# A change to a kernel

A Trainium2 kernel in Tile. Each change is traced through the code before it is run; then its result is given, and at the end why.

## The inputs

From the reference program:

~~~python
D_MODEL = 1024
BATCH = 1
SEQ = 1024
DEPTH = 1
N_META = 16
GRID_W = 64
M_HEADS = 4
M_DV = 256
M_DK = 128
M_INNER = M_HEADS * M_DV
M_CONV = 3
M_CHUNK = 64
NA_HEADS = 8
NA_DH = 64
NA_INNER = NA_HEADS * NA_DH
NA_WIN_H_MAX = 8
NA_WIN_W = 16
NA_SEG_W = NA_WIN_W
NA_REGION_W = 2 * NA_WIN_W
N_BRANCH = 2
D_FF = 4 * D_MODEL
EPS = 1e-6
NEG_LOG_GATE = -1e9
OFF_MX = 0
OFF_MO = OFF_MX + M_INNER
OFF_MG = OFF_MO + M_INNER
OFF_Q = OFF_MG + 4 * M_HEADS
OFF_K = OFF_Q + NA_INNER
OFF_V = OFF_K + NA_INNER
OFF_G = OFF_V + NA_INNER
D_IN_PROJ = OFF_G + N_BRANCH * D_MODEL
kernel_name = "hybrid_mlstm_natten_block"
_first_inputs = setup_inputs
_narrow_inputs = setup_inputs
~~~

The reference program's inputs, by name, type and shape:

~~~text
x: float32 [1, 1024, 1024]
meta_tokens: float32 [16, 1024]
norm1_g: float32 [1024]
w_in: float32 [1024, 5648]
mlstm_conv_w: float32 [3, 1, 1024]
mlstm_conv_b: float32 [1024]
mlstm_wq: float32 [4, 256, 128]
mlstm_wk: float32 [4, 256, 128]
mlstm_gate_b: float32 [4, 4]
mlstm_norm_g: float32 [4, 256]
mlstm_skip: float32 [1024]
na_q_norm_g: float32 [64]
na_k_norm_g: float32 [64]
na_rpb: float32 [8, 15, 31]
na_meta_bias: float32 [8, 16]
w_branch_a: float32 [1024, 1024]
w_branch_b: float32 [512, 1024]
w_out: float32 [1024, 1024]
norm2_g: float32 [1024]
w_ff1: float32 [1024, 4096]
w_ff2: float32 [4096, 1024]
~~~

## The kernel

This version passes the check below.

~~~python
from collections import deque
from contextlib import ExitStack
import numpy as np
import concourse.bass as bass
import concourse.tile as tile
from concourse import mybir
F32 = mybir.dt.float32
F32R = mybir.dt.float32r
AF = mybir.ActivationFunctionType
OP = mybir.AluOpType
PSUM = bass.MemoryType.PSUM
DRAM = bass.MemoryType.DRAM
D = 1024
S = 1024
NM = 16
L = S + NM
KC = 8
EPS = 1e-6
BIG = 1e30
NB3 = ((0, 352), (352, 352), (704, 336))
NB2 = ((NM, 512), (NM + 512, 512))
REG0 = (0, 8, 24, 32)
NSLOT = 46
C_G1, C_G2, C_CW, C_CB, C_NG, C_SK, C_GQ, C_GK, C_GB, NCOL = 0, 8, 16, 40, 48, 56, 64, 65, 66, 67
K_ID, K_ON, K_MF, K_MB, K_CM, NCON = 0, 128, 256, 384, 512, 544
class Filler:
    def __init__(self):
        self.jobs = deque()
        self.done = set()
        self.debt = 0.0
    def add(self, name, gen):
        self.jobs.append((name, gen))
    def _step(self):
        name, gen = self.jobs[0]
        try:
            return next(gen)
        except StopIteration:
            self.jobs.popleft()
            self.done.add(name)
            return 0.0
    def fill(self, us):
        self.debt += us
        while self.debt > 0 and self.jobs:
            self.debt -= self._step()
        if not self.jobs:
            self.debt = 0.0
    def need(self, name):
        while name not in self.done:
            self._step()
        self.debt = min(self.debt, 0.0)
class Weights:
    def __init__(self, nc, slot, raw, ahead):
        self.nc, self.slot, self.raw, self.ahead = nc, slot, raw, ahead
        self.srcs = []
        self.raws = {}
        self.parts = {}
        self.n_dma = 0
        self.n_split = 0
    def add(self, src, n):
        self.srcs.append((src, n))
        return len(self.srcs) - 1
    def load_to(self, i):
        while self.n_dma <= min(i, len(self.srcs) - 1):
            src, n = self.srcs[self.n_dma]
            t = self.raw(f"wr{self.n_dma}")
            dst = t[:, 0:n * src.shape[-1]]
            if n > 1:
                dst = dst.rearrange("p (a b) -> p a b", a=n)
            self.nc.sync.dma_start(dst, src)
            self.raws[self.n_dma] = (t, n * src.shape[-1])
            self.n_dma += 1
    def split_to(self, i):
        while self.n_split <= min(i, len(self.srcs) - 1):
            j = self.n_split
            self.load_to(j + self.ahead)
            t, w = self.raws.pop(j)
            h = self.slot(f"wh{j}", F32R)
            l = self.slot(f"wl{j}", F32R)
            self.nc.scalar.copy(h[:, 0:w], t[:, 0:w])
            self.nc.gpsimd.tensor_sub(l[:, 0:w], t[:, 0:w], h[:, 0:w].bitcast(F32))
            self.parts[j] = (h, l)
            self.n_split += 1
    def get(self, i, ahead=1):
        self.split_to(i + ahead)
        return self.parts.pop(i)
def build(tc, A, taps=None):
    nc = tc.nc
    taps = taps or {}
    V, SC, GP, PE = nc.vector, nc.scalar, nc.gpsimd, nc.tensor
    dma = nc.sync.dma_start
    ctx = ExitStack()
    def tap(name, ap):
        if name in taps:
            dma(taps[name], ap)
    cp = ctx.enter_context(tc.tile_pool(name="const", bufs=1))
    sp = ctx.enter_context(tc.tile_pool(name="slots", bufs=NSLOT))
    psg = ctx.enter_context(tc.tile_pool(name="psg", bufs=2, space=PSUM))
    psx = ctx.enter_context(tc.tile_pool(name="psx", bufs=6, space=PSUM))
    dp = ctx.enter_context(tc.tile_pool(name="scratch", bufs=1, space=DRAM))
    qp = ctx.enter_context(tc.tile_pool(name="tiny", bufs=8))
    def slot(name, dt=F32):
        return sp.tile([128, L], dt, name=name, tag="S")
    def bank(name="x"):
        return psx.tile([128, 512], F32, name=name, tag="x")
    def gbank(name="g"):
        return psg.tile([128, 512], F32, name=name, tag="g")
    def tiny(n=1, name="tn"):
        return qp.tile([128, 8], F32, name=name, tag="tiny")[:, 0:n]
    def mm3(out, ah, al, bh, bl, first, last):
        PE.matmul(out, ah, bh, start=first, stop=False)
        PE.matmul(out, ah, bl, start=False, stop=False)
        PE.matmul(out, al, bh, start=False, stop=last)
    cols = cp.tile([128, NCOL], F32, name="cols")
    con = cp.tile([128, NCON], F32, name="con")
    xt = [slot(f"x{t}") for t in range(8)]
    xmeta = slot("xmeta")
    dma(xt[0][:, 0:D], A["x"][0:128, :])
    dma(con, A["con"])
    dma(cols, A["cols"])
    for t in range(1, 8):
        dma(xt[t][:, 0:D], A["x"][t * 128:(t + 1) * 128, :])
    dma(xmeta[0:NM, 0:D], A["meta"])
    ident = con[:, K_ID:K_ID + 128]
    ones_blk = con[:, K_ON:K_ON + 128]
    eps_t = cp.tile([128, 1], F32, name="eps")
    V.memset(eps_t, EPS)
    def col(i):
        return cols[:, i:i + 1]
    F = Filler()
    W = Weights(nc, slot, slot, 1)
    def wcol(src, c0, kc, width=128):
        return W.add(src[:, c0:c0 + width].rearrange("(k p) c -> p k c", p=128), kc)
    def wrow(src, r0):
        return W.add(src[r0:r0 + 128, :], 1)
    def rstd(out, ss, n, p=128):
        m = ss.shape[-1]
        v = tiny(m, "rv")[0:p]
        a = tiny(m, "ra")[0:p]
        r = tiny(m, "rr")[0:p]
        V.tensor_scalar(v, ss, 1.0 / n, EPS, OP.mult, OP.add)
        SC.activation(a, v, AF.Sqrt)
        V.reciprocal(r, a)
        V.tensor_tensor(a, r, r, OP.mult)
        V.tensor_tensor(a, a, v, OP.mult)
        V.tensor_scalar(a, a, -0.5, 1.5, OP.mult, OP.add)
        V.tensor_tensor(out, r, a, OP.mult)
    w_in = A["w_in"]
    OFF_MO, OFF_MG, OFF_Q, OFF_K, OFF_V, OFF_G = 1024, 2048, 2064, 2576, 3088, 3600
    w_mx, w_mo, w_q, w_k, w_v = {}, {}, {}, {}, {}
    for j in (0, 1):
        w_mx[j] = wcol(w_in, j * 128, KC)
    for u in range(4):
        for j in (2 * u, 2 * u + 1):
            w_mo[j] = wcol(w_in, OFF_MO + j * 128, KC)
        if u < 3:
            for j in (2 * u + 2, 2 * u + 3):
                w_mx[j] = wcol(w_in, j * 128, KC)
    for u in range(4):
        w_q[u] = wcol(w_in, OFF_Q + u * 128, KC)
        w_k[u] = wcol(w_in, OFF_K + u * 128, KC)
        w_v[u] = wcol(w_in, OFF_V + u * 128, KC)
    w_gb = [wcol(w_in, OFF_G + D + j * 128, KC) for j in range(8)]
    w_b = [wcol(A["w_b"], j * 128, 4) for j in range(8)]
    w_ga = [wcol(w_in, OFF_G + j * 128, KC) for j in range(8)]
    w_a = [wcol(A["w_a"], j * 128, KC) for j in range(8)]
    w_o = [wrow(A["w_out"], k * 128) for k in range(8)]
    w_1, w_2 = {}, {}
    for f in range(5):
        w_1[f] = wcol(A["w_ff1"], f * 128, KC)
        if f > 0:
            w_2[f - 1] = wrow(A["w_ff2"], (f - 1) * 128)
    for g in range(1, 8):
        for f in range(4 * g + 1, 4 * g + 5):
            if f < 32:
                w_1[f] = wcol(A["w_ff1"], f * 128, KC)
            w_2[f - 1] = wrow(A["w_ff2"], (f - 1) * 128)
    W.load_to(1)
    wg_raw = slot("wg_raw")
    dma(wg_raw[:, 0:128].rearrange("p (k c) -> p k c", k=KC),
        w_in[:, OFF_MG:OFF_MG + 16].rearrange("(k p) c -> p k c", p=128))
    xh = [slot(f"xh{k}", F32R) for k in range(KC)]
    xl = [slot(f"xl{k}", F32R) for k in range(KC)]
    ss = cp.tile([128, 16], F32, name="ss1")
    rs = cp.tile([128, 16], F32, name="rs1")
    junk = slot("junk")
    for t in range(8):
        SC.activation(junk[:, 0:D], xt[t][:, 0:D], AF.Square, accum_out=ss[:, t:t + 1])
        rstd(rs[:, t:t + 1], ss[:, t:t + 1], D)
        V.tensor_scalar(xt[t][:, 0:D], xt[t][:, 0:D], rs[:, t:t + 1], None, OP.mult)
        if t == 3:
            SC.activation(junk[0:NM, 0:D], xmeta[0:NM, 0:D], AF.Square, accum_out=ss[0:NM, 8:9])
            rstd(rs[0:NM, 8:9], ss[0:NM, 8:9], D, NM)
            V.tensor_scalar(xmeta[0:NM, 0:D], xmeta[0:NM, 0:D], rs[0:NM, 8:9], None, OP.mult)
            pm = bank("pm")
            for k in range(KC):
                PE.transpose(pm[:, k * NM:(k + 1) * NM], xmeta[0:NM, k * 128:(k + 1) * 128], ident[0:NM, 0:NM])
            for k in range(KC):
                SC.activation(xh[k][:, 0:NM], pm[:, k * NM:(k + 1) * NM], AF.Copy, scale=col(C_G1 + k))
                V.scalar_tensor_tensor(xl[k][:, 0:NM], pm[:, k * NM:(k + 1) * NM], col(C_G1 + k),
                                       xh[k][:, 0:NM].bitcast(F32), OP.mult, OP.subtract)
        if t % 4 == 3:
            n0 = NM + (t // 4) * 512
            for k in range(KC):
                pt = bank("pt")
                for i in range(4):
                    PE.transpose(pt[:, i * 128:(i + 1) * 128], xt[t - 3 + i][:, k * 128:(k + 1) * 128], ident)
                SC.activation(xh[k][:, n0:n0 + 512], pt, AF.Copy, scale=col(C_G1 + k))
                V.scalar_tensor_tensor(xl[k][:, n0:n0 + 512], pt, col(C_G1 + k),
                                       xh[k][:, n0:n0 + 512].bitcast(F32), OP.mult, OP.subtract)
    def gemm_in(wi, blocks, evac, ks=KC, act=(xh, xl), off=0):
        wh, wl = W.get(wi)
        for b, (n0, n) in enumerate(blocks):
            ps = gbank()
            for k in range(ks):
                c = slice(k * 128, (k + 1) * 128)
                mm3(ps[:, 0:n], wh[:, c], wl[:, c], act[0][k][:, n0 - off:n0 - off + n],
                    act[1][k][:, n0 - off:n0 - off + n], k == 0, k == ks - 1)
                yield 3 * n * 0.000422
            evac(b, n0, n, ps[:, 0:n])
    xm = {}
    def job_xm(j):
        xm[j] = slot(f"xm{j}")
        yield from gemm_in(w_mx[j], NB3, lambda b, n0, n, ps: SC.copy(xm[j][:, n0:n0 + n], ps))
    tmo = {}
    def job_mo(j):
        tmo[j] = slot(f"tmo{j}")
        yield from gemm_in(w_mo[j], NB2, lambda b, n0, n, ps: SC.activation(
            tmo[j][:, n0 - NM:n0 - NM + n], ps, AF.Tanh, scale=0.5))
    msp = ExitStack()
    mp = msp.enter_context(tc.tile_pool(name="m", bufs=2))
    gi = slot("gi")
    def job_gates():
        wgf = slot("wgf")
        V.memset(wgf[:, 0:1024], 0.0)
        gv = wgf[:, 0:1024].rearrange("p (k c) -> p k c", k=KC)
        rv = wg_raw[:, 0:128].rearrange("p (k c) -> p k c", k=KC)
        for src, dst in ((0, 0), (4, 64), (8, 32), (12, 96)):
            V.tensor_copy(gv[:, :, dst:dst + 4], rv[:, :, src:src + 4])
        gh, gl = slot("gh", F32R), slot("gl", F32R)
        SC.copy(gh[:, 0:1024], wgf[:, 0:1024])
        V.tensor_sub(gl[:, 0:1024], wgf[:, 0:1024], gh[:, 0:1024].bitcast(F32))
        for n0, n in NB3:
            ps = gbank()
            for k in range(KC):
                c = slice(k * 128, (k + 1) * 128)
                mm3(ps[:, 0:n], gh[:, c], gl[:, c], xh[k][:, n0:n0 + n], xl[k][:, n0:n0 + n], k == 0, k == KC - 1)
                yield 3 * n * 0.000422
            SC.activation(gi[:, n0:n0 + n], ps[:, 0:n], AF.Identity, bias=col(C_GB))
    F.add("gates", job_gates())
    for j in (0, 1):
        F.add(f"xm{j}", job_xm(j))
    for u in range(4):
        for j in (2 * u, 2 * u + 1):
            F.add(f"mo{j}", job_mo(j))
        if u < 3:
            for j in (2 * u + 2, 2 * u + 3):
                F.add(f"xm{j}", job_xm(j))
    F.need("gates")
    R = 36
    tm = cp.tile([128, 8, 2, 4, 4], F32, name="tm")
    kam = cp.tile([NM, 4], F32, name="kam")
    decb = cp.tile([128, 8, 8], F32, name="decb")
    rowd = dp.tile([8, S], F32, name="rowd")
    decd = dp.tile([8, 8], F32, name="decd")
    def gate_math():
        li, ff, e1, lf, d0, b, m = (slot(f"gt{i}") for i in range(7))
        rev = slice(L - 1, NM - 1, -1)
        V.tensor_copy(li[0:R, 0:L], gi[0:R, 0:L])
        V.tensor_copy(ff[0:R, 0:L], gi[64:64 + R, 0:L])
        V.memset(li[32:36, 0:NM], -1e9)
        V.tensor_copy(li[32:36, NM:L], gi[32:36, rev])
        V.tensor_copy(ff[32:36, NM:L], gi[96:100, rev])
        SC.activation(e1[0:R, :], ff[0:R, :], AF.Abs)
        SC.activation(e1[0:R, :], e1[0:R, :], AF.Exp, scale=-1.0)
        SC.activation(e1[0:R, :], e1[0:R, :], AF.Ln, bias=1.0)
        V.scalar_tensor_tensor(lf[0:R, :], ff[0:R, :], 0.0, e1[0:R, :], OP.min, OP.subtract)
        V.memset(lf[32:36, 0:NM], 0.0)
        GP.memset(d0[0:R, :], 1.0)
        GP.memset(d0[0:R, 0:1], 0.0)
        GP.memset(d0[0:R, NM:L].rearrange("p (c t) -> p c t", t=128)[:, :, 0:1], 0.0)
        yield
        V.tensor_tensor_scan(b[0:R, :], d0[0:R, :], lf[0:R, :], 0.0, OP.mult, OP.add)
        V.tensor_tensor_scan(m[0:R, :], lf[0:R, :], li[0:R, :], 0.0, OP.add, OP.max)
        yield
        ch = lambda t: t[0:R, NM:L].rearrange("p (c t) -> p c t", t=128)
        bend = ch(b)[:, :, 127:128]
        mnew = ch(m)[:, :, 127:128]
        mprev = m[0:R, NM - 1:L - 1].rearrange("p (c t) -> p c t", t=128)[:, :, 0:1]
        ra, w, ka, g = e1, ff, d0, lf
        V.tensor_sub(ra[0:R, :], b[0:R, :], m[0:R, :])
        V.tensor_tensor(ch(w), ch(ra), mprev.to_broadcast([R, 8, 128]), OP.add)
        SC.activation(ch(w), ch(w), AF.Exp)
        V.tensor_sub(li[0:R, :], li[0:R, :], b[0:R, :])
        dl = mp.tile([R, 8, 1], F32, name="dl", bufs=1)
        V.tensor_sub(dl, bend, mnew)
        V.tensor_tensor(ch(ka), ch(li), dl.to_broadcast([R, 8, 128]), OP.add)
        dm = mp.tile([R, 1], F32, name="dm", bufs=1)
        V.tensor_sub(dm, b[0:R, NM - 1:NM], m[0:R, NM - 1:NM])
        V.tensor_scalar(ka[0:R, 0:NM], li[0:R, 0:NM], dm, None, OP.add)
        SC.activation(ka[0:R, :], ka[0:R, :], AF.Exp)
        dc = mp.tile([R, 8, 1], F32, name="dc", bufs=1)
        V.tensor_add(dc, dl, mprev)
        SC.activation(dc, dc, AF.Exp)
        SC.activation(g[0:R, :], m[0:R, :], AF.Exp, scale=-1.0)
        yield
        t1, t2, rn = slot("t1"), slot("t2"), gi
        GP.memset(t1[:, 0:S], 0.0)
        GP.memset(t2[:, 0:S], 0.0)
        for dst, p, src in ((rn, 0, ra), (t1, 0, li), (t1, 64, ka), (t2, 0, w), (t2, 64, g)):
            V.tensor_copy(dst[p:p + 4, 0:S], src[0:4, NM:L])
            GP.tensor_copy(dst[p + 32:p + 36, 0:S], src[32:36, rev])
        dma(rowd[0:4, :], rn[0:4, 0:S])
        dma(rowd[4:8, :], rn[32:36, 0:S])
        dma(decd[0:4, :], dc[0:4].rearrange("p c o -> p (c o)"))
        dma(decd[4:8, :], dc[32:36].rearrange("p c o -> p (c o)"))
        dma(decb.rearrange("p a b -> p (a b)"),
            decd.rearrange("a b -> (a b)").rearrange("(o n) -> o n", o=1).to_broadcast([128, 64]))
        yield
        pk = bank("pk")
        PE.transpose(pk[0:NM, 0:R], ka[0:R, 0:NM], ident[0:R, 0:R])
        V.tensor_copy(kam, pk[0:NM, 0:4])
        for i, tt in enumerate((t1, t2)):
            for c4 in range(2):
                pt = bank("pt")
                for c in range(4):
                    PE.transpose(pt[:, c * 128:(c + 1) * 128], tt[:, (c4 * 4 + c) * 128:(c4 * 4 + c + 1) * 128], ident)
                V.tensor_copy(tm[:, c4 * 4:c4 * 4 + 4, i],
                              pt.rearrange("p (c g r) -> p c g r", c=4, g=4)[:, :, :, 0:4])
        yield
    gm = gate_math()
    ya = {}
    sx = {}
    def conv(u, e):
        j = 2 * u + e
        x_, c_ = xm[j], slot(f"xc{j}")
        SC.activation(c_, x_, AF.Identity, scale=col(C_CW + 8 + j), bias=col(C_CB + j))
        V.scalar_tensor_tensor(c_[:, 1:L], x_[:, 0:L - 1], col(C_CW + j), c_[:, 1:L], OP.mult, OP.add)
        V.scalar_tensor_tensor(c_[:, 0:L - 1], x_[:, 1:L], col(C_CW + 16 + j), c_[:, 0:L - 1], OP.mult, OP.add)
        t_ = slot(f"xt{j}")
        SC.activation(t_, c_, AF.Tanh, scale=0.5)
        V.scalar_tensor_tensor(c_, t_, 1.0, c_, OP.add, OP.mult)
        h_, l_ = slot(f"xch{j}", F32R), slot(f"xcl{j}", F32R)
        V.tensor_copy(h_, c_)
        V.tensor_sub(l_, c_, h_.bitcast(F32))
        sx[j] = c_
        return h_, l_
    def head(u):
        wr = mp.tile([128, 4, 128], F32, name="wqkr", tag="wqkr", bufs=1)
        dma(wr[:, 0:2], A["wq"][u].rearrange("(e p) d -> p e d", p=128))
        dma(wr[:, 2:4], A["wk"][u].rearrange("(e p) d -> p e d", p=128))
        wqk = slot(f"wqk{u}", F32R)
        wv = wqk[:, 0:1024].rearrange("p (l a d) -> p l a d", l=2, a=4)
        SC.copy(wv[:, 0], wr)
        GP.tensor_sub(wv[:, 1], wr, wv[:, 0].bitcast(F32))
        F.need(f"xm{2 * u + 1}")
        vh = [slot(f"vh{u}{i}", F32R) for i in range(2)]
        vl = [slot(f"vl{u}{i}", F32R) for i in range(2)]
        va = lambda t: t.rearrange("p (c e) -> p c e", c=4)
        vmh = mp.tile([NM, 260], F32R, name="vmh", tag="vmh", bufs=1)
        vml = mp.tile([NM, 260], F32R, name="vml", tag="vml", bufs=1)
        for i in range(2):
            GP.memset(va(vh[i])[:, :, 256:257].bitcast(F32), 1.0)
            GP.memset(va(vh[i])[:, :, 257:260].bitcast(F32), 0.0)
            GP.memset(va(vl[i])[:, :, 256:260].bitcast(F32), 0.0)
        GP.memset(vmh[:, 256:257].bitcast(F32), 1.0)
        GP.memset(vmh[:, 257:260].bitcast(F32), 0.0)
        GP.memset(vml[:, 256:260].bitcast(F32), 0.0)
        xc = [conv(u, 0)]
        F.fill(2)
        xc.append(conv(u, 1))
        F.fill(3)
        for c2 in range(4):
            pt = bank("pt")
            for c in range(2):
                for e in range(2):
                    c0 = NM + (c2 * 2 + c) * 128
                    PE.transpose(pt[:, (c * 2 + e) * 128:(c * 2 + e + 1) * 128], xm[2 * u + e][:, c0:c0 + 128], ident)
            dh = va(vh[c2 // 2])[:, (c2 % 2) * 2:(c2 % 2) * 2 + 2, 0:256]
            dl = va(vl[c2 // 2])[:, (c2 % 2) * 2:(c2 % 2) * 2 + 2, 0:256]
            pv = pt.rearrange("p (c e) -> p c e", c=2)
            SC.copy(dh, pv)
            V.tensor_sub(dl, pv, dh.bitcast(F32))
            F.fill(1)
        pt = bank("pt")
        for e in range(2):
            PE.transpose(pt[0:NM, e * 128:(e + 1) * 128], xm[2 * u + e][:, 0:NM], ident)
        SC.copy(vmh[:, 0:256], pt[0:NM, 0:256])
        V.tensor_sub(vml[:, 0:256], pt[0:NM, 0:256], vmh[:, 0:256].bitcast(F32))
        F.fill(4)
        qh, ql = slot(f"qh{u}", F32R), slot(f"ql{u}", F32R)
        for b in range(2):
            ps = bank("pq")
            for e in range(2):
                h_, l_ = xc[e]
                n = slice(NM + b * 512, NM + b * 512 + 512)
                mm3(ps, wv[:, 0, e], wv[:, 1, e], h_[:, n], l_[:, n], e == 0, e == 1)
            o = slice(b * 512, b * 512 + 512)
            SC.copy(qh[:, o], ps)
            V.tensor_sub(ql[:, o], ps, qh[:, o].bitcast(F32))
        kf = slot(f"kf{u}")
        for n0, n in NB3:
            ps = bank("pk")
            for e in range(2):
                h_, l_ = xc[e]
                mm3(ps[:, 0:n], wv[:, 0, 2 + e], wv[:, 1, 2 + e], h_[:, n0:n0 + n], l_[:, n0:n0 + n], e == 0, e == 1)
            SC.activation(kf[:, n0:n0 + n], ps[:, 0:n], AF.Copy, scale=0.25 * 128.0 ** -0.5)
        kh, kl = slot(f"kh{u}", F32R), slot(f"kl{u}", F32R)
        V.tensor_copy(kh, kf)
        GP.tensor_sub(kl, kf, kh.bitcast(F32))
        for _ in gm:
            F.fill(6)
        sa = []
        for d in range(2):
            r_ = slot(f"ra{u}{d}")
            dma(r_[:, 0:S], rowd[d * 4 + u:d * 4 + u + 1, :].to_broadcast([128, S]))
            k0 = (K_MF, K_MB)[d]
            mk = con[:, k0:k0 + 128].rearrange("p (o t) -> p o t", o=1).to_broadcast([128, 8, 128])
            rv = r_[:, 0:S].rearrange("p (c t) -> p c t", c=8)
            GP.tensor_tensor(rv, rv, mk, OP.add)
            for c in range(8):
                SC.activation(rv[:, c], rv[:, c], AF.Exp, bias=tm[:, c, 0, d, u:u + 1])
            sa.append(r_)
        F.fill(2)
        kt = slot(f"kt{u}")
        for c4 in range(2):
            pt = bank("pt")
            for c in range(4):
                c0 = NM + (c4 * 4 + c) * 128
                PE.transpose(pt[:, c * 128:(c + 1) * 128], kf[:, c0:c0 + 128], ident)
            SC.copy(kt[:, c4 * 512:(c4 + 1) * 512], pt)
        pm = bank("pm")
        PE.transpose(pm[0:NM, 0:128], kf[:, 0:NM], ident)
        kmh = mp.tile([NM, 128], F32R, name="kmh", tag="kmh", bufs=1)
        kml = mp.tile([NM, 128], F32R, name="kml", tag="kml", bufs=1)
        SC.activation(kmh, pm[0:NM, 0:128], AF.Copy, scale=kam[:, u:u + 1])
        V.scalar_tensor_tensor(kml, pm[0:NM, 0:128], kam[:, u:u + 1], kmh.bitcast(F32), OP.mult, OP.subtract)
        st = slot(f"st{u}")
        for c4 in range(2):
            ps = bank("ps")
            for c in range(4):
                c0 = (c4 * 4 + c) * 128
                sl, sm = slice(c0, c0 + 128), slice(NM + c0, NM + c0 + 128)
                mm3(ps[:, c * 128:(c + 1) * 128], kh[:, sm], kl[:, sm], qh[:, sl], ql[:, sl], True, True)
            SC.copy(st[:, c4 * 512:(c4 + 1) * 512], ps)
        F.fill(2)
        smh, sml = [], []
        for d in range(2):
            V.tensor_tensor(sa[d][:, 0:S], sa[d][:, 0:S], st[:, 0:S], OP.mult)
            h_, l_ = slot(f"smh{u}{d}", F32R), slot(f"sml{u}{d}", F32R)
            V.tensor_copy(h_[:, 0:S], sa[d][:, 0:S])
            (V, GP)[d].tensor_sub(l_[:, 0:S], sa[d][:, 0:S], h_[:, 0:S].bitcast(F32))
            smh.append(h_)
            sml.append(l_)
        F.fill(4)
        def kw(d, c):
            h_ = mp.tile([128, 128], F32R, name="kwh", tag=f"kwh{d}")
            l_ = mp.tile([128, 128], F32R, name="kwl", tag=f"kwl{d}")
            s = tm[:, c, 0, 2 + d, u:u + 1]
            src = kt[:, c * 128:(c + 1) * 128]
            SC.activation(h_, src, AF.Copy, scale=s)
            V.scalar_tensor_tensor(l_, src, s, h_.bitcast(F32), OP.mult, OP.subtract)
            return h_, l_
        def state(d, cprev, ps, i):
            c_ = mp.tile([128, 260], F32, name="C", tag=f"C{d}")
            if cprev is None:
                V.tensor_copy(c_[:, 0:258], ps[:, 0:258])
            else:
                V.scalar_tensor_tensor(c_[:, 0:258], cprev[:, 0:258], decb[:, d * 4 + u, i:i + 1], ps[:, 0:258],
                                       OP.mult, OP.add)
            h_ = mp.tile([128, 260], F32R, name="Ch", tag=f"Ch{d}")
            l_ = mp.tile([128, 260], F32R, name="Cl", tag=f"Cl{d}")
            SC.copy(h_[:, 0:258], c_[:, 0:258])
            GP.tensor_sub(l_[:, 0:258], c_[:, 0:258], h_[:, 0:258].bitcast(F32))
            return c_, h_, l_
        ht = [slot(f"ht{u}{i}") for i in range(2)]
        hv = [t[:, 0:1024].rearrange("p (c e) -> p c e", c=4) for t in ht]
        pu = bank("pu")
        mm3(pu[:, 0:258], kmh, kml, vmh[:, 0:258], vml[:, 0:258], True, True)
        st_f = state(0, None, pu, 0)
        C = [st_f, None]
        kws = [kw(0, 0), kw(1, 7)]
        seen = [False] * 8
        ssh = mp.tile([128, 8], F32, name="ssh", tag="ssh")
        rsh = mp.tile([128, 8], F32, name="rsh", tag="rsh")
        def finish(cs):
            for c in cs:
                jk = mp.tile([128, 256], F32, name="jk", tag="jk", bufs=1)
                SC.activation(jk, hv[c // 4][:, c % 4], AF.Square, accum_out=ssh[:, c:c + 1])
            for c in (cs[0], cs[2]):
                rstd(rsh[:, c:c + 2], ssh[:, c:c + 2], 256)
            for c in cs:
                V.tensor_scalar(hv[c // 4][:, c % 4], hv[c // 4][:, c % 4], rsh[:, c:c + 1], None, OP.mult)
        def finish2(cs):
            for e in range(2):
                j = 2 * u + e
                pt = bank("pt")
                for i, c in enumerate(cs):
                    PE.transpose(pt[:, i * 128:(i + 1) * 128], hv[c // 4][:, c % 4, e * 128:(e + 1) * 128], ident)
                for i in (0, 2):
                    n0 = cs[i] * 128
                    o = ya[j][:, n0:n0 + 256]
                    V.scalar_tensor_tensor(o, pt[:, i * 128:i * 128 + 256], col(C_NG + j), o, OP.mult, OP.add)
                    V.scalar_tensor_tensor(o, tmo[j][:, n0:n0 + 256], 1.0, o, OP.add, OP.mult)
        for i in range(8):
            pn, pu, pi = [], [], []
            cc = (i, 7 - i)
            for d in range(2):
                c = cc[d]
                s = slice(c * 128, (c + 1) * 128)
                v_h, v_l = va(vh[c // 4])[:, c % 4, 0:258], va(vl[c // 4])[:, c % 4, 0:258]
                p_ = bank("pn")
                mm3(p_[:, 0:258], smh[d][:, s], sml[d][:, s], v_h, v_l, True, True)
                pn.append(p_)
            for d in range(2):
                c = cc[d]
                v_h, v_l = va(vh[c // 4])[:, c % 4, 0:258], va(vl[c // 4])[:, c % 4, 0:258]
                p_ = None
                if i < 7:
                    p_ = bank("pu")
                    mm3(p_[:, 0:258], kws[d][0], kws[d][1], v_h, v_l, True, True)
                pu.append(p_)
            for d in range(2):
                s = slice(cc[d] * 128, (cc[d] + 1) * 128)
                p_ = None
                if C[d] is not None:
                    p_ = bank("pi")
                    mm3(p_[:, 0:258], qh[:, s], ql[:, s], C[d][1][:, 0:258], C[d][2][:, 0:258], True, True)
                pi.append(p_)
            nn = []
            for d in range(2):
                n_ = mp.tile([128, 258], F32, name="nn", tag=f"nn{d}")
                SC.copy(n_, pn[d][:, 0:258])
                nn.append(n_)
            if i < 7:
                nxt = []
                for d in range(2):
                    nxt.append(state(d, C[d][0] if C[d] else None, pu[d], i))
                    kws[d] = kw(d, (i + 1, 6 - i)[d])
            for d in range(2):
                c = cc[d]
                n_ = nn[d]
                if pi[d] is not None:
                    V.scalar_tensor_tensor(n_, pi[d][:, 0:258], tm[:, c, 1, d, u:u + 1], n_, OP.mult, OP.add)
                a = tiny(1, "da")
                den = n_[:, 256:257]
                V.tensor_scalar(a, den, tm[:, c, 1, 2 + d, u:u + 1], None, OP.max)
                V.scalar_tensor_tensor(a, den, -1.0, a, OP.mult, OP.max)
                V.reciprocal(a, a)
                o = hv[c // 4][:, c % 4]
                if seen[c]:
                    V.scalar_tensor_tensor(o, n_[:, 0:256], a, o, OP.mult, OP.add)
                else:
                    V.tensor_scalar(o, n_[:, 0:256], a, None, OP.mult)
                    seen[c] = True
            if i < 7:
                C = nxt
            if i == 0:
                for e in range(2):
                    j = 2 * u + e
                    ya[j] = sx.pop(j)[:, NM:L]
                    GP.tensor_scalar(ya[j], ya[j], col(C_SK + j), 0.5, OP.mult, OP.mult)
            F.fill(2.6)
            if i == 5:
                F.need(f"mo{2 * u + 1}")
                finish((2, 3, 4, 5))
            if i == 6:
                finish2((2, 3, 4, 5))
        finish((0, 1, 6, 7))
        F.fill(4)
        finish2((0, 1, 6, 7))
        for j in (2 * u, 2 * u + 1):
            tap(f"ya{j}", ya[j][:, 0:S])
    rpbd = dp.tile([4, 16, 8, 480], F32, name="rpbd")
    mbias = cp.tile([128, 8, NM], F32, name="mbias")
    def bias_prep():
        dma(mbias.rearrange("p h m -> p (h m)"),
            A["mbias"].rearrange("h m -> (h m)").rearrange("(o n) -> o n", o=1).to_broadcast([128, 128]))
        GP.tensor_scalar(mbias, mbias, -1.0, 1.0, OP.mult, OP.mult)
        for i in range(4):
            t_ = slot(f"rb{i}")
            tv = t_[0:64, 0:960]
            dma(tv, A["rpb"][:, i * 960:(i + 1) * 960])
            tv = tv.rearrange("p (a c) -> p a c", c=32)
            cm = con[0:64, K_CM:K_CM + 32].rearrange("p (o c) -> p o c", o=1).to_broadcast([64, 30, 32])
            V.scalar_tensor_tensor(tv, tv, -1.0, cm, OP.mult, OP.add)
            dma(rpbd.rearrange("s c h n -> (s c) h n")[:, 2 * i:2 * i + 2],
                t_[0:64, 0:960].rearrange("p (h n) -> p h n", h=2))
    NAT = {}
    def job_na(u):
        qf = slot(f"nqf{u}")
        yield from gemm_in(w_q[u], NB2, lambda b, n0, n, ps: SC.copy(qf[:, n0 - NM:n0 - NM + n], ps))
        kf = slot(f"nkf{u}")
        yield from gemm_in(w_k[u], NB3, lambda b, n0, n, ps: SC.copy(kf[:, n0:n0 + n], ps))
        NAT[u] = (qf, kf)
    def job_nb(u):
        qf, kf = NAT.pop(u)
        vf = slot(f"nvf{u}")
        gv = gemm_in(w_v[u], NB3, lambda b, n0, n, ps: SC.copy(vf[:, n0:n0 + n], ps))
        sq, sk = slot(f"nsq{u}"), slot(f"nsk{u}")
        GP.tensor_tensor(sq[:, 0:S], qf[:, 0:S], qf[:, 0:S], OP.mult)
        SC.activation(sk, kf, AF.Square)
        for _ in range(8):
            yield next(gv)
        for s_, blocks in ((sq, ((0, 512), (512, 512))), (sk, NB3)):
            for n0, n in blocks:
                ps = bank("pr")
                PE.matmul(ps[:, 0:n], ones_blk, s_[:, n0:n0 + n], start=True, stop=True)
                SC.activation(s_[:, n0:n0 + n], ps[:, 0:n], AF.Ln, scale=1.0 / 64, bias=eps_t)
            yield 1.7
        SC.activation(sq[:, 0:S], sq[:, 0:S], AF.Exp, scale=-0.5)
        SC.activation(sk, sk, AF.Exp, scale=-0.5)
        for _ in range(6):
            yield next(gv)
        qh, ql = slot(f"nqh{u}", F32R), slot(f"nql{u}", F32R)
        kh, kl = slot(f"nkh{u}", F32R), slot(f"nkl{u}", F32R)
        qn = slot(f"nqn{u}")
        V.tensor_scalar(qf[:, 0:S], qf[:, 0:S], col(C_GQ), -0.125, OP.mult, OP.mult)
        for h_ in range(2):
            c = slice(h_ * 512, h_ * 512 + 512)
            V.tensor_tensor(
                qn[:, c].rearrange("p (s r c) -> p r s c", s=4, r=8),
                qf[:, c].rearrange("p (r s c) -> p r s c", s=4, r=8),
                sq[:, c].rearrange("p (r s c) -> p r s c", s=4, r=8), OP.mult)
        V.tensor_copy(qh[:, 0:S], qn[:, 0:S])
        GP.tensor_sub(ql[:, 0:S], qn[:, 0:S], qh[:, 0:S].bitcast(F32))
        V.scalar_tensor_tensor(kf, kf, col(C_GK), sk, OP.mult, OP.mult)
        V.tensor_copy(kh, kf)
        GP.tensor_sub(kl, kf, kh.bitcast(F32))
        yield from gv
        vs = [slot(f"nvs{u}{i}") for i in range(2)]
        vr = vf[:, NM:L].rearrange("p (r c) -> p r c", c=64)
        for s_ in range(4):
            V.tensor_copy(vs[s_ // 2][:, (s_ % 2) * 512:(s_ % 2) * 512 + 512].rearrange("p (r c) -> p r c", c=32),
                          vr[:, :, REG0[s_]:REG0[s_] + 32])
        pm = bank("pm")
        PE.transpose(pm[0:NM, 0:128], vf[:, 0:NM], ident)
        vm = cp.tile([NM, 2, 128], F32R, name="vm", tag="vm", bufs=2)
        SC.copy(vm[:, 0], pm[0:NM, 0:128])
        V.tensor_sub(vm[:, 1], pm[0:NM, 0:128], vm[:, 0].bitcast(F32))
        NAT[u] = (qh, ql, kh, kl, vs, vm)
    yb = {}
    def na_pair(u):
        F.need(f"nb{u}")
        qh, ql, kh, kl, vs, vm = NAT.pop(u)
        yb[u] = slot(f"yb{u}")
        tiles = [(s_, h_) for s_ in range(4) for h_ in range(2)]
        vreg, smat, pts = {}, {}, {}
        def s0(i):
            s_, h_ = tiles[i]
            if h_ == 0:
                pv = bank("pv")
                for j in range(4):
                    PE.transpose(pv[:, j * 128:(j + 1) * 128],
                                 vs[s_ // 2][:, (s_ % 2) * 512 + j * 128:(s_ % 2) * 512 + (j + 1) * 128], ident)
                v_ = slot(f"vreg{u}{s_}", F32R)
                SC.copy(v_[:, 0:512], pv)
                V.tensor_sub(v_[:, 512:1024], pv, v_[:, 0:512].bitcast(F32))
                vreg[s_] = v_
            bt = BT[i % 2]
            r0s = []
            for r in range(8):
                gr = h_ * 8 + r
                r0 = min(max(gr - 4, 0), 8)
                dr0 = r0 - gr + 7
                k0 = (r0 - 4 * h_) * 32
                dma(bt[r * 16:(r + 1) * 16, 0:2, k0:k0 + 256],
                    rpbd[s_, :, 2 * u:2 * u + 2, dr0 * 32:dr0 * 32 + 256])
            GP.tensor_copy(bt[:, 0:2, 384:400], mbias[:, 2 * u:2 * u + 2, :])
            out = []
            for hd in range(2):
                p = slice(hd * 64, hd * 64 + 64)
                ps = bank("ps")
                q_ = slice(h_ * 512 + s_ * 128, h_ * 512 + s_ * 128 + 128)
                kv = lambda t: t[p, NM:L].rearrange("p (r c) -> p r c", c=64)[:, 4 * h_:4 * h_ + 12,
                                                                              REG0[s_]:REG0[s_] + 32]
                mm3(ps[:, 0:384], qh[p, q_], ql[p, q_], kv(kh), kv(kl), True, True)
                mm3(ps[:, 384:400], qh[p, q_], ql[p, q_], kh[p, 0:NM], kl[p, 0:NM], True, True)
                out.append(ps)
            smat[i] = out
        def s1(i):
            P = PT_[i % 2]
            bt = BT[i % 2]
            mn = tiny(2, "mn")
            sm = tiny(2, "sm")
            for hd in range(2):
                V.tensor_tensor_reduce(P[:, hd, 0:400], smat[i][hd][:, 0:400], bt[:, hd, 0:400], 1.0, 3e38,
                                       OP.add, OP.min, mn[:, hd:hd + 1])
                SC.activation(P[:, hd, 0:400], P[:, hd, 0:400], AF.Exp, bias=mn[:, hd:hd + 1], scale=-1.0,
                              accum_out=sm[:, hd:hd + 1])
            V.reciprocal(sm, sm)
            for hd in range(2):
                GP.tensor_scalar(P[:, hd, 0:400], P[:, hd, 0:400], sm[:, hd:hd + 1], 1.0, OP.mult, OP.mult)
        def s2(i):
            P = PT_[i % 2]
            th, tl = slot(f"pth{u}{i}", F32R), slot(f"ptl{u}{i}", F32R)
            for hd in range(2):
                ps = bank("pp")
                for b in range(4):
                    PE.transpose(ps[:, b * 128:(b + 1) * 128], P[:, hd, b * 128:(b + 1) * 128], ident)
                c = slice(hd * 512, hd * 512 + 512)
                SC.copy(th[:, c], ps)
                V.tensor_sub(tl[:, c], ps, th[:, c].bitcast(F32))
            pts[i] = (th, tl)
        def s3(i):
            s_, h_ = tiles[i]
            th, tl = (t[:, 0:1024].rearrange("p (h b q) -> p h b q", h=2, b=4) for t in pts.pop(i))
            v_ = vreg[s_]
            ps = bank("po")
            po = ps[:, 0:256].rearrange("p (h q) -> p h q", h=2)
            for b in range(3):
                c = (h_ + b) * 128
                mm3(po, v_[:, c:c + 128], v_[:, 512 + c:512 + c + 128], th[:, :, b, :], tl[:, :, b, :], b == 0, False)
            mm3(po, vm[:, 0], vm[:, 1], th[0:NM, :, 3, :], tl[0:NM, :, 3, :], False, True)
            for hd in range(2):
                p = slice(hd * 64, hd * 64 + 64)
                o = yb[u][p, h_ * 512:h_ * 512 + 512].rearrange("p (r c) -> p r c", c=64)[:, :, s_ * 16:s_ * 16 + 16]
                SC.copy(o, ps[p, hd * 128:hd * 128 + 128].rearrange("p (r c) -> p r c", c=16))
        n = len(tiles)
        for i in range(n + 2):
            if i < n:
                s0(i)
            if 0 <= i - 1 < n:
                s2(i - 1)
            if i < n:
                s1(i)
            F.fill(1.9)
            if 0 <= i - 2 < n:
                s3(i - 2)
            F.fill(1.9)
        tap(f"yb{u}", yb[u][:, 0:S])
    bias_prep()
    for u in range(3):
        head(u)
    F.add("na0", job_na(0))
    head(3)
    msp.close()
    F.add("nb0", job_nb(0))
    NP = ctx.enter_context(tc.tile_pool(name="nap", bufs=1))
    for u in range(1, 4):
        F.add(f"na{u}", job_na(u))
        F.add(f"nb{u}", job_nb(u))
    gate = {}
    def job_g(wi, key):
        gate[key] = slot(f"g{key}")
        yield from gemm_in(wi, NB2, lambda b, n0, n, ps: SC.activation(
            gate[key][:, n0 - NM:n0 - NM + n], ps, AF.Tanh, scale=0.5))
    for j in range(8):
        F.add(f"gb{j}", job_g(w_gb[j], f"b{j}"))
    BT = [NP.tile([128, 2, 400], F32, name=f"bt{i}") for i in range(2)]
    PT_ = [NP.tile([128, 2, 512], F32, name=f"P{i}") for i in range(2)]
    for i in range(2):
        GP.memset(BT[i], BIG)
        GP.memset(PT_[i][:, :, 400:512], 0.0)
    for u in range(4):
        na_pair(u)
    def split(src, name):
        h_, l_ = slot(name + "h", F32R), slot(name + "l", F32R)
        SC.copy(h_[:, 0:S], src[:, 0:S])
        GP.tensor_sub(l_[:, 0:S], src[:, 0:S], h_[:, 0:S].bitcast(F32))
        return h_, l_
    ybs = []
    for u in range(4):
        ybs.append(split(yb[u], f"yb{u}"))
        F.fill(6)
    for j in range(8):
        F.need(f"gb{j}")
    def run(gen):
        for _ in gen:
            pass
    def ev_b(j):
        def ev(b, n0, n, ps):
            o = gate[f"b{j}"][:, n0:n0 + n]
            V.scalar_tensor_tensor(o, o, 1.0, ps, OP.add, OP.mult)
        return ev
    NBS = ((0, 512), (512, 512))
    for j in range(8):
        run(gemm_in(w_b[j], NBS, ev_b(j), 4, ([t[0] for t in ybs], [t[1] for t in ybs])))
    yas = []
    for j in range(8):
        run(job_g(w_ga[j], f"a{j}"))
        if j >= 5:
            for _ in range(2):
                yas.append(split(ya[len(yas)], f"ya{len(yas)}"))
    while len(yas) < 8:
        yas.append(split(ya[len(yas)], f"ya{len(yas)}"))
    mh = [[slot(f"mh{h_}{i}", F32R) for i in range(4)] for h_ in range(2)]
    ml = [[slot(f"ml{h_}{i}", F32R) for i in range(4)] for h_ in range(2)]
    def ev_a(j):
        def ev(b, n0, n, ps):
            ga, gb = gate[f"a{j}"][:, n0:n0 + n], gate[f"b{j}"][:, n0:n0 + n]
            V.scalar_tensor_tensor(ga, ga, 1.0, ps, OP.add, OP.mult)
            V.scalar_tensor_tensor(ga, gb, 2.0, ga, OP.mult, OP.add)
            c = slice((j % 2) * 512, (j % 2) * 512 + 512)
            h_, l_ = mh[b][j // 2][:, c], ml[b][j // 2][:, c]
            SC.copy(h_, ga)
            GP.tensor_sub(l_, ga, h_.bitcast(F32))
        return ev
    for j in range(8):
        run(gemm_in(w_a[j], NBS, ev_a(j), 8, ([t[0] for t in yas], [t[1] for t in yas])))
    W.split_to(w_o[7])
    wo = [W.parts.pop(w_o[k]) for k in range(8)]
    h2 = []
    zh = [[None] * 4 for _ in range(2)]
    zl = [[None] * 4 for _ in range(2)]
    zs = {}
    def norm2(t):
        jk = slot("jk2")
        SC.activation(jk[:, 0:D], h2[t][:, 0:D], AF.Square, accum_out=ss[:, t:t + 1])
        rstd(rs[:, t:t + 1], ss[:, t:t + 1], D)
        V.tensor_scalar(jk[:, 0:D], h2[t][:, 0:D], rs[:, t:t + 1], None, OP.mult)
        zs[t] = jk
    def zt(h_, k):
        pt = bank("pt")
        for i in range(4):
            PE.transpose(pt[:, i * 128:(i + 1) * 128], zs[h_ * 4 + i][:, k * 128:(k + 1) * 128], ident)
        if k % 2 == 0:
            zh[h_][k // 2] = slot(f"zh{h_}{k}", F32R)
            zl[h_][k // 2] = slot(f"zl{h_}{k}", F32R)
        c = slice((k % 2) * 512, (k % 2) * 512 + 512)
        a, b = zh[h_][k // 2][:, c], zl[h_][k // 2][:, c]
        SC.activation(a, pt, AF.Copy, scale=col(C_G2 + k))
        V.scalar_tensor_tensor(b, pt, col(C_G2 + k), a.bitcast(F32), OP.mult, OP.subtract)
    for t in range(8):
        xr = slot(f"xr{t}")
        dma(xr[:, 0:D], A["x"][t * 128:(t + 1) * 128, :])
        h_ = slot(f"h2{t}")
        for n in range(2):
            ps = gbank()
            c = slice(n * 512, n * 512 + 512)
            for k in range(8):
                m = slice((k % 2) * 512 + (t % 4) * 128, (k % 2) * 512 + (t % 4) * 128 + 128)
                mm3(ps, mh[t // 4][k // 2][:, m], ml[t // 4][k // 2][:, m], wo[k][0][:, c], wo[k][1][:, c],
                    k == 0, k == 7)
            V.scalar_tensor_tensor(h_[:, c], ps, 0.25, xr[:, c], OP.mult, OP.add)
        h2.append(h_)
        norm2(t)
        if t in (5, 6):
            for k in range((t - 5) * 4, (t - 5) * 4 + 4):
                zt(0, k)
    z2 = {}
    def ff1_half(f, wh, wl, n):
        ps = gbank()
        for k in range(8):
            c = slice(k * 128, (k + 1) * 128)
            m = slice((k % 2) * 512, (k % 2) * 512 + 512)
            mm3(ps, wh[:, c], wl[:, c], zh[n][k // 2][:, m], zl[n][k // 2][:, m], k == 0, k == 7)
        if n == 0:
            z2[f] = (slot(f"z2h{f}", F32R), slot(f"z2l{f}", F32R))
        r = slot("r")
        c = slice(n * 512, n * 512 + 512)
        h_, l_ = z2[f][0][:, c], z2[f][1][:, c]
        SC.activation(r[:, 0:512], ps, AF.Relu)
        V.tensor_tensor(r[:, 512:1024], r[:, 0:512], r[:, 0:512], OP.mult)
        SC.activation(h_, r[:, 0:512], AF.Square)
        V.tensor_sub(l_, r[:, 512:1024], h_.bitcast(F32))
    w1s = {}
    w2s = {}
    def ff1(f):
        wh, wl = w1s.pop(f) if f in w1s else W.get(w_1[f], 2)
        for n in range(2):
            ff1_half(f, wh, wl, n)
    def ff2(g, last):
        fs = range(4 * g, 4 * g + 4)
        for f in fs:
            w2s[f] = W.get(w_2[f], 0)
        for t in range(8):
            for n in range(2):
                ps = bank("pf")
                c = slice(n * 512, n * 512 + 512)
                for f in fs:
                    a, b = z2[f]
                    m = slice(t * 128, t * 128 + 128)
                    mm3(ps, a[:, m], b[:, m], w2s[f][0][:, c], w2s[f][1][:, c], f == 4 * g, f == 4 * g + 3)
                V.tensor_add(h2[t][:, c], h2[t][:, c], ps)
                if last:
                    dma(A["out"][t * 128:(t + 1) * 128, c], h2[t][:, c])
        for f in fs:
            z2.pop(f)
            w2s.pop(f)
    for k in range(8):
        zt(1, k)
    for f in range(4):
        ff1(f)
    for g in range(8):
        if g < 7:
            ff1(4 * g + 4)
        ff2(g, g == 7)
        if g < 7:
            for f in range(4 * g + 5, 4 * g + 8):
                ff1(f)
    ctx.close()
def layout(inp):
    f = lambda n: np.ascontiguousarray(np.asarray(inp[n]))
    out = {}
    out["x"] = f("x").reshape(S, D)
    out["meta"] = f("meta_tokens")
    out["w_in"] = f("w_in")
    out["w_a"] = f("w_branch_a")
    out["w_b"] = f("w_branch_b")
    out["w_out"] = f("w_out")
    out["w_ff1"] = f("w_ff1")
    out["w_ff2"] = f("w_ff2")
    out["wq"] = f("mlstm_wq")
    out["wk"] = f("mlstm_wk")
    out["mbias"] = f("na_meta_bias")
    cols = np.zeros((128, NCOL), np.float32)
    pk = lambda a: a.reshape(-1, 128).T
    cols[:, C_G1:C_G1 + 8] = pk(f("norm1_g"))
    cols[:, C_G2:C_G2 + 8] = pk(f("norm2_g"))
    cols[:, C_CW:C_CW + 24] = pk(f("mlstm_conv_w").reshape(3 * 1024))
    cols[:, C_CB:C_CB + 8] = pk(f("mlstm_conv_b"))
    cols[:, C_NG:C_NG + 8] = pk(f("mlstm_norm_g").reshape(1024))
    cols[:, C_SK:C_SK + 8] = pk(f("mlstm_skip"))
    cols[:, C_GQ] = np.tile(f("na_q_norm_g"), 2)
    cols[:, C_GK] = np.tile(f("na_k_norm_g"), 2)
    gb = f("mlstm_gate_b")
    for i, p in enumerate((0, 64, 32, 96)):
        cols[p:p + 4, C_GB] = gb[i]
    out["cols"] = cols
    con = np.zeros((128, NCON), np.float32)
    con[:, K_ID:K_ID + 128] = np.eye(128, dtype=np.float32)
    con[0:64, K_ON:K_ON + 64] = 1.0
    con[64:128, K_ON + 64:K_ON + 128] = 1.0
    i = np.arange(128)
    con[:, K_MF:K_MF + 128] = np.where(i[None, :] >= i[:, None], 0.0, -BIG)
    con[:, K_MB:K_MB + 128] = np.where(i[None, :] <= i[:, None], 0.0, -BIG)
    qc = (np.arange(4)[:, None] * 16 + np.arange(16)[None, :]).reshape(64, 1)
    kc = (np.repeat(np.array(REG0), 16)[:, None] + np.arange(32)[None, :])
    w0 = np.clip(qc - 8, 0, 48)
    ok = (kc >= w0) & (kc < w0 + 16)
    con[0:64, K_CM:K_CM + 32] = np.where(ok, 0.0, BIG)
    out["con"] = con
    dc = np.clip(kc - qc, -15, 15) + 15
    rpb = f("na_rpb")[:, :, dc]
    out["rpb"] = np.ascontiguousarray(rpb.transpose(2, 0, 1, 3)).reshape(64, 8 * 15 * 32)
    return out
def kernel(**inputs):
    import concourse.bacc as bacc
    from concourse.bass_utils import run_bass_kernel_spmd
    arrays = layout(inputs)
    nc = bacc.Bacc("TRN2", target_bir_lowering=False, num_devices=1, dynamic_dma_scratch_size=1024)
    aps = {n: nc.dram_tensor(n, a.shape, mybir.dt.from_np(a.dtype), kind="ExternalInput").ap()
           for n, a in arrays.items()}
    aps["out"] = nc.dram_tensor("out", (S, D), F32, kind="ExternalOutput").ap()
    with tile.TileContext(nc) as tc:
        build(tc, aps)
    r = run_bass_kernel_spmd(nc, [arrays], core_ids=[0])
    return np.asarray(r.results[0]["out"]).reshape(1, S, D)
~~~

## The check

Each version is built for the chip and then run in the instruction-level simulator with its race detector on. The run must end, and the outputs must be finite and agree with the reference within bounds. A version can fail by a data race, a semaphore race, a deadlock, NaN or inf, wrong values, a read of memory that it has not written, or a refusal by the build. The simulator fills memory that was never written with NaN and refuses most reads of bytes that still belong to an earlier tile. Tile gives a tile its slot at its first write; tiles of one tag take their slots in the order in which the code first writes them, while other ready work may be reordered; a deadlock over slots is found when the kernel is built.

## Change 1, to the kernel above

~~~diff
--- before.py
+++ after.py
@@ -22,7 +22,7 @@
 REG0 = (0, 8, 24, 32)
 NSLOT = 46
 C_G1, C_G2, C_CW, C_CB, C_NG, C_SK, C_GQ, C_GK, C_GB, NCOL = 0, 8, 16, 40, 48, 56, 64, 65, 66, 67
-K_ID, K_ON, K_MF, K_MB, K_CM, NCON = 0, 128, 256, 384, 512, 544
+K_ID, K_ON, K_CM, NCON = 0, 128, 256, 288
 class Filler:
     def __init__(self):
         self.jobs = deque()
@@ -228,6 +228,8 @@
             tmo[j][:, n0 - NM:n0 - NM + n], ps, AF.Tanh, scale=0.5))
     msp = ExitStack()
     mp = msp.enter_context(tc.tile_pool(name="m", bufs=2))
+    masks = mp.tile([128, 256], F32, name="masks", bufs=1)
+    dma(masks, A["masks"])
     gi = slot("gi")
     def job_gates():
         wgf = slot("wgf")
@@ -413,8 +415,7 @@
         for d in range(2):
             r_ = slot(f"ra{u}{d}")
             dma(r_[:, 0:S], rowd[d * 4 + u:d * 4 + u + 1, :].to_broadcast([128, S]))
-            k0 = (K_MF, K_MB)[d]
-            mk = con[:, k0:k0 + 128].rearrange("p (o t) -> p o t", o=1).to_broadcast([128, 8, 128])
+            mk = masks[:, d * 128:d * 128 + 128].rearrange("p (o t) -> p o t", o=1).to_broadcast([128, 8, 128])
             rv = r_[:, 0:S].rearrange("p (c t) -> p c t", c=8)
             GP.tensor_tensor(rv, rv, mk, OP.add)
             for c in range(8):
@@ -611,8 +612,10 @@
         SC.activation(sk, sk, AF.Exp, scale=-0.5)
         for _ in range(6):
             yield next(gv)
-        qh, ql = slot(f"nqh{u}", F32R), slot(f"nql{u}", F32R)
         kh, kl = slot(f"nkh{u}", F32R), slot(f"nkl{u}", F32R)
+        V.scalar_tensor_tensor(kf, kf, col(C_GK), sk, OP.mult, OP.mult)
+        V.tensor_copy(kh, kf)
+        GP.tensor_sub(kl, kf, kh.bitcast(F32))
         qn = slot(f"nqn{u}")
         V.tensor_scalar(qf[:, 0:S], qf[:, 0:S], col(C_GQ), -0.125, OP.mult, OP.mult)
         for h_ in range(2):
@@ -621,11 +624,10 @@
                 qn[:, c].rearrange("p (s r c) -> p r s c", s=4, r=8),
                 qf[:, c].rearrange("p (r s c) -> p r s c", s=4, r=8),
                 sq[:, c].rearrange("p (r s c) -> p r s c", s=4, r=8), OP.mult)
+        yield next(gv)
+        qh, ql = slot(f"nqh{u}", F32R), slot(f"nql{u}", F32R)
         V.tensor_copy(qh[:, 0:S], qn[:, 0:S])
         GP.tensor_sub(ql[:, 0:S], qn[:, 0:S], qh[:, 0:S].bitcast(F32))
-        V.scalar_tensor_tensor(kf, kf, col(C_GK), sk, OP.mult, OP.mult)
-        V.tensor_copy(kh, kf)
-        GP.tensor_sub(kl, kf, kh.bitcast(F32))
         yield from gv
         vs = [slot(f"nvs{u}{i}") for i in range(2)]
         vr = vf[:, NM:L].rearrange("p (r c) -> p r c", c=64)
@@ -652,7 +654,7 @@
                 for j in range(4):
                     PE.transpose(pv[:, j * 128:(j + 1) * 128],
                                  vs[s_ // 2][:, (s_ % 2) * 512 + j * 128:(s_ % 2) * 512 + (j + 1) * 128], ident)
-                v_ = slot(f"vreg{u}{s_}", F32R)
+                v_ = NP.tile([128, 1024], F32R, name="vreg", tag="vreg", bufs=2)
                 SC.copy(v_[:, 0:512], pv)
                 V.tensor_sub(v_[:, 512:1024], pv, v_[:, 0:512].bitcast(F32))
                 vreg[s_] = v_
@@ -692,7 +694,8 @@
                 GP.tensor_scalar(P[:, hd, 0:400], P[:, hd, 0:400], sm[:, hd:hd + 1], 1.0, OP.mult, OP.mult)
         def s2(i):
             P = PT_[i % 2]
-            th, tl = slot(f"pth{u}{i}", F32R), slot(f"ptl{u}{i}", F32R)
+            th = NP.tile([128, 1024], F32R, name="pth", tag="pth", bufs=1)
+            tl = NP.tile([128, 1024], F32R, name="ptl", tag="ptl", bufs=1)
             for hd in range(2):
                 ps = bank("pp")
                 for b in range(4):
@@ -735,7 +738,8 @@
     head(3)
     msp.close()
     F.add("nb0", job_nb(0))
-    NP = ctx.enter_context(tc.tile_pool(name="nap", bufs=1))
+    nsp = ExitStack()
+    NP = nsp.enter_context(tc.tile_pool(name="nap", bufs=1))
     for u in range(1, 4):
         F.add(f"na{u}", job_na(u))
         F.add(f"nb{u}", job_nb(u))
@@ -753,8 +757,14 @@
         GP.memset(PT_[i][:, :, 400:512], 0.0)
     for u in range(4):
         na_pair(u)
-    def split(src, name):
-        h_, l_ = slot(name + "h", F32R), slot(name + "l", F32R)
+    nsp.close()
+    LP = ctx.enter_context(tc.tile_pool(name="late", bufs=1))
+    W.raw = lambda name: LP.tile([128, 1024], F32, name=name, tag="wr", bufs=3)
+    W.ahead = 2
+    def late(name, dt=F32):
+        return LP.tile([128, 1024], dt, name=name, tag="r", bufs=4)
+    def split(src, name, new=slot):
+        h_, l_ = new(name + "h", F32R), new(name + "l", F32R)
         SC.copy(h_[:, 0:S], src[:, 0:S])
         GP.tensor_sub(l_[:, 0:S], src[:, 0:S], h_[:, 0:S].bitcast(F32))
         return h_, l_
@@ -780,17 +790,19 @@
         run(job_g(w_ga[j], f"a{j}"))
         if j >= 5:
             for _ in range(2):
-                yas.append(split(ya[len(yas)], f"ya{len(yas)}"))
+                yas.append(split(ya[len(yas)], f"ya{len(yas)}", late if len(yas) < 2 else slot))
     while len(yas) < 8:
-        yas.append(split(ya[len(yas)], f"ya{len(yas)}"))
-    mh = [[slot(f"mh{h_}{i}", F32R) for i in range(4)] for h_ in range(2)]
-    ml = [[slot(f"ml{h_}{i}", F32R) for i in range(4)] for h_ in range(2)]
+        yas.append(split(ya[len(yas)], f"ya{len(yas)}", late if len(yas) < 2 else slot))
+    mh = [[None] * 4 for _ in range(2)]
+    ml = [[None] * 4 for _ in range(2)]
     def ev_a(j):
         def ev(b, n0, n, ps):
             ga, gb = gate[f"a{j}"][:, n0:n0 + n], gate[f"b{j}"][:, n0:n0 + n]
             V.scalar_tensor_tensor(ga, ga, 1.0, ps, OP.add, OP.mult)
             V.scalar_tensor_tensor(ga, gb, 2.0, ga, OP.mult, OP.add)
             c = slice((j % 2) * 512, (j % 2) * 512 + 512)
+            if j % 2 == 0:
+                mh[b][j // 2], ml[b][j // 2] = slot(f"mh{b}{j}", F32R), slot(f"ml{b}{j}", F32R)
             h_, l_ = mh[b][j // 2][:, c], ml[b][j // 2][:, c]
             SC.copy(h_, ga)
             GP.tensor_sub(l_, ga, h_.bitcast(F32))
@@ -846,7 +858,7 @@
             mm3(ps, wh[:, c], wl[:, c], zh[n][k // 2][:, m], zl[n][k // 2][:, m], k == 0, k == 7)
         if n == 0:
             z2[f] = (slot(f"z2h{f}", F32R), slot(f"z2l{f}", F32R))
-        r = slot("r")
+        r = late("r")
         c = slice(n * 512, n * 512 + 512)
         h_, l_ = z2[f][0][:, c], z2[f][1][:, c]
         SC.activation(r[:, 0:512], ps, AF.Relu)
@@ -922,8 +934,8 @@
     con[0:64, K_ON:K_ON + 64] = 1.0
     con[64:128, K_ON + 64:K_ON + 128] = 1.0
     i = np.arange(128)
-    con[:, K_MF:K_MF + 128] = np.where(i[None, :] >= i[:, None], 0.0, -BIG)
-    con[:, K_MB:K_MB + 128] = np.where(i[None, :] <= i[:, None], 0.0, -BIG)
+    out["masks"] = np.concatenate([np.where(i[None, :] >= i[:, None], 0.0, -BIG),
+                                   np.where(i[None, :] <= i[:, None], 0.0, -BIG)], 1).astype(np.float32)
     qc = (np.arange(4)[:, None] * 16 + np.arange(16)[None, :]).reshape(64, 1)
     kc = (np.repeat(np.array(REG0), 16)[:, None] + np.arange(32)[None, :])
     w0 = np.clip(qc - 8, 0, 48)
~~~

### Trace

1. The hunks, in order.
 - Constants: `con` shrinks from 544 to 288 columns; `K_CM` becomes 256.
 - `masks`, a [128, 256] tile in pool "m" with `bufs=1`, is loaded from `A["masks"]`.
 - `head`: `mk` reads `masks`.
 - `job_nb`: `kh, kl` are made before `qn`, `qh`, `ql`, and one `yield next(gv)` is added.
 - `s0`: `vreg` moves from tag S to pool "nap", 2 buffers.
 - `s2`: `th`, `tl` move to "nap", 1 buffer each.
 - `NP` is now in its own stack `nsp`, closed after the four `na_pair` calls. Pool "late" follows, with `wr` (3 buffers) and `r` (4 buffers). `W.raw` and `W.ahead` are changed.
 - `split` takes an allocator; `ya` 0 and 1 use `late`.
 - `mh`/`ml` are created inside `ev_a`.
 - `ff1_half`: `r = late("r")`.
 - `layout`: `out["masks"]` replaces two column ranges of `con`.

2. Constants and masks. The remaining users of `con` are `K_ID` 0:128, `K_ON` 128:256 and `K_CM` 256:288, and 288 equals `NCON`. No `K_MF` or `K_MB` reader remains. `out["masks"]` is two [128,128] arrays joined on axis 1 and cast to float32, giving [128,256]. `kernel` makes a DRAM tensor for every key of `arrays`, so `A["masks"]` exists. With d = 0 the slice is 0:128 (i >= row), with d = 1 it is 128:256 (i <= row), the same as `K_MF` and `K_MB`. The DMA writes all 256 columns before head(0) reads. The last reader is head(3), before `msp.close()`.

3. Space, in bytes per partition, with each tile rounded up to 32.
 - const: cols 288, con 1152, eps 32, ss 64, rs 64, tm 1024, kam 32, decb 256, mbias 512, vm 2048. Sum 5472.
 - slots: 46 x 4160 = 191360. tiny: 8 x 32 = 256. Base 197088.
 - "m": dl, dm, dc 96; wqkr 2048; vmh, vml 2112; kmh, kml 1024; kw 4096; C, Ch, Cl 12 x 1056 = 12672; nn 4224; ssh, rsh 128; jk 1024; masks 1024. Sum 28448, total 225536.
 - "nap": BT 6400, PT_ 8192, vreg 8192, pth 4096, ptl 4096. Sum 30976, total 228064.
 - "late": 7 x 4096 = 28672, total 225760.
 The Trainium skill, in its SBUF page, gives 224 KiB active per partition, 229376 bytes, less a descriptor scratch. The kernel asks for a scratch of 1024, which leaves 228352. The peak fits by 288 bytes. Without the move of the masks out of `con` it would have been 229088 and would not fit. Any small reserve the builder keeps is not visible, so some risk stays.

4. `job_nb` order. Does the new order read something already overwritten? `kf` is scaled in place with `sk`, then `kh` copies it and `kl` subtracts. `qf` and `sq` are untouched by that. `qn` is written before the yield, and `qh`, `ql` after it. Nobody else holds `qn` or `qf`, because `NAT[u]` was popped and is refilled only at the end.
 `gv` yields 3 blocks x 8 = 24 times; 8 + 6 + 1 = 15 are taken explicitly and 9 are left to `yield from gv`, so no StopIteration escapes. The total debt paid to the filler is unchanged.

5. Slots in `job_nb`. Old, at `kl`: vf, kf, qh, ql, kh, kl, and sk or qn around them, 6 to 7. New: at `kh` sk is free and qf, kf, vf, sq, kh = 5; at `kl` 6; at `qn` qf, sq, vf, kh, kl, qn = 6; at `ql` vf, kh, kl, qn, qh, ql = 6. At the added yield only vf, kh, kl, qn are live, 4. Tag S gets no tighter.

6. `vreg`, 2 buffers. `vreg` for s_ is written at s0(2s_) and last read in s3(2s_+1), iteration 2s_+3. The third, at iteration 4, needs the first, last read in iteration 3. The second pair: iteration 6 needs s_ = 1, last read in iteration 5. The next `na_pair` starts after s3(7) in iteration 9. This rotation agrees with code order.

7. `pth` and `ptl`, 1 buffer. Iteration i writes `s0(i)`, `s2(i-1)`, `s1(i)`, fill, `s3(i-2)`. At i = 2, s2(1) writes `th` while `th` of tile 0 is still to be read by s3(0), which stands later in the code. Is this a cycle? The blocked instructions are `SC.copy(th[:, c], ps)` of tile 1 and the `tl` subtraction after it. For release of tile 0, the matmuls of s3(0) must run. They need th/tl of tile 0 (written in iteration 1), vreg 0, `vm`, and a bank `po`. None reads tile 1's `th`.

8. Could the bank order close the cycle? Tag x is written in order: [pv], ps, ps, pp, pp, any filler banks, po. The two `pp` banks of tile 1 are filled by transposes of `PT_[1]`, ready since s1(1), and stay held. The two `ps` banks are drained by s1(2), which writes `PT_[0]`, last read by the transposes of s2(0). Filler banks `pr` and `pm` drain into S tiles or `vm`, never into `pth`. 2 pp banks stay held of 6, and the pv, ps and filler ones drain without `pth`. So `po` obtains a bank.

9. Could tag S close it? The first `yb[u]` write comes after the filler's S tiles, but the release of `th` needs only the matmuls, not `SC.copy(o, ...)`. S tiles of the filler wait on no reader of tile 1's `th`. The final trip, i = 8, has s2(7) waiting for s3(6) in the same way; i = 9 has only s3(7). The wait is therefore met by moving ready work ahead of the blocked copy. It costs overlap, and no dependency cycle exists.

10. Pool reuse. BT, PT_, vreg, pth and ptl have no user after the loop; the remaining filler jobs are gates `gb`, which use S and gbank. "late" lies over the freed zone, the same kind of hand-over as "m" to "nap", with waits made by Tile.

11. Weights. At split j, `load_to(j + 2)` makes raws j, j+1, j+2 live: 3 of 3. The split of j then frees one before j+3 loads. At the switch one raw is still in tag S and is popped from `raws` normally. Width is 8 x 128 = 1024 or 512, or a 1024 row, within [128,1024]. `W.split_to(w_o[7])` follows the same loop.

12. `late` tag r. `ya` 0 and 1 take h and l each, 4 of 4, last read by the `w_a` GEMMs. `r` is first written in `ff1`, after those. `NBS` reads columns 0:1024, inside the tile. `len(yas)` is evaluated before the append, so exactly two splits use it.

13. `mh`/`ml`. For j = 0, b = 0 and b = 1 create index 0; j = 1 writes columns 512:1024 of the same tiles; j = 6 creates index 3 and j = 7 fills it. Every read of `mh[t // 4][k // 2]` finds both halves. First writes keep the old order, and S pressure drops because raws, `r` and four `ya` parts left it.

14. Weighing. No fault was established. The riskiest new access is the single-buffer `th` write before the textually later s3 read; it closes because `mm3(po, ...)` of s3(i-2) depends on nothing blocked. Next is the 288-byte space margin. The forecast is a pass, with a build-time deadlock and a space refusal as the remaining risks.

Verdict before the run: it passes the check (chance of passing: 77 in 100).

### Result

The version passed the check.

## Why change 1 passed

A near version was refused by the build:

~~~text
ValueError: Not enough space for pool "nap" with 30.25 kb per partition, max_allocated=0 in MemoryType.SB. There was 29.375 kb per partition left
  Pool allocated at kernel.py:741
  line 958, in kernel: build(tc, aps)
  line 903, in build: ctx.close()
~~~

From that version to this one (the hunks that bear on the fault; 3 others are left out):

~~~diff
--- before.py
+++ after.py
@@ -23,5 +23,5 @@
 NSLOT = 46
 C_G1, C_G2, C_CW, C_CB, C_NG, C_SK, C_GQ, C_GK, C_GB, NCOL = 0, 8, 16, 40, 48, 56, 64, 65, 66, 67
-K_ID, K_ON, K_MF, K_MB, K_CM, NCON = 0, 128, 256, 384, 512, 544
+K_ID, K_ON, K_CM, NCON = 0, 128, 256, 288
 class Filler:
     def __init__(self):
@@ -229,4 +229,6 @@
     msp = ExitStack()
     mp = msp.enter_context(tc.tile_pool(name="m", bufs=2))
+    masks = mp.tile([128, 256], F32, name="masks", bufs=1)
+    dma(masks, A["masks"])
     gi = slot("gi")
     def job_gates():
@@ -414,6 +416,5 @@
             r_ = slot(f"ra{u}{d}")
             dma(r_[:, 0:S], rowd[d * 4 + u:d * 4 + u + 1, :].to_broadcast([128, S]))
-            k0 = (K_MF, K_MB)[d]
-            mk = con[:, k0:k0 + 128].rearrange("p (o t) -> p o t", o=1).to_broadcast([128, 8, 128])
+            mk = masks[:, d * 128:d * 128 + 128].rearrange("p (o t) -> p o t", o=1).to_broadcast([128, 8, 128])
             rv = r_[:, 0:S].rearrange("p (c t) -> p c t", c=8)
             GP.tensor_tensor(rv, rv, mk, OP.add)
@@ -935,6 +935,6 @@
     con[64:128, K_ON + 64:K_ON + 128] = 1.0
     i = np.arange(128)
-    con[:, K_MF:K_MF + 128] = np.where(i[None, :] >= i[:, None], 0.0, -BIG)
-    con[:, K_MB:K_MB + 128] = np.where(i[None, :] <= i[:, None], 0.0, -BIG)
+    out["masks"] = np.concatenate([np.where(i[None, :] >= i[:, None], 0.0, -BIG),
+                                   np.where(i[None, :] <= i[:, None], 0.0, -BIG)], 1).astype(np.float32)
     qc = (np.arange(4)[:, None] * 16 + np.arange(16)[None, :]).reshape(64, 1)
     kc = (np.repeat(np.array(REG0), 16)[:, None] + np.arange(32)[None, :])
~~~

Space while pool "nap" is open is where this version could most easily break. The code adds up to 5472 bytes for const, 191360 for the 46 slots and 256 for tiny, or 197088 per partition. "nap" needs 6400 + 8192 + 8192 + 4096 + 4096 = 30976 bytes, the message's 30.25 kb.

The near version kept both masks in `con`, which stays allocated throughout. It had 29.375 kb, or 30080 bytes, left, so it was 896 short.

Here `K_ID, K_ON, K_CM, NCON = 0, 128, 256, 288` takes 1024 bytes out of `con`. The masks move to `mp.tile([128, 256], F32, name="masks", bufs=1)`, which `msp.close()` releases before "nap" opens. That leaves 31104 bytes, a margin of 128. Pool "m" grows to 28448 and "late" needs 28672, so both fit. The deciding rule, that a pool must fit in what is left, comes from the message.

The masks' last reader is `head(3)`, ahead of `msp.close()`.

The single `pth` and `ptl` buffers hold because the `mm3(po, ...)` calls of `s3(i-2)` need nothing that `s2(i-1)` writes. The build accepted that order.

On a chip. No chip run of this version is shown, and a pass in the simulator leaves that open.

The trace in hindsight. The forecast was right. Step 3 decided it, with correct pool sums.

Its limit is false: "leaves 228352". The near version's base of 198112 plus the 30080 left gives 228192, 160 fewer. The SBUF page's 224 KiB less the requested scratch therefore disagrees with the message, and no printed line explains the 160. So "fits by 288 bytes", repeated in step 14, is false; the margin is 128.

Step 5's old count "6 to 7" at `kl` is 6 in code order: vf, kf, qh, ql, kh, kl. Its conclusion stands.

The result settles step 3's doubt about a builder reserve and the slot-deadlock question of steps 7 to 9, which rested partly on reordering of ready work.

To carry over. When buffers move into a pool that opens after another closes, add up every pool live at that moment in bytes and leave room for a small builder reserve. Check that data moved into the earlier pool has its last reader before that pool closes.
